# A change to a kernel

A Trainium2 kernel in Tile. Each change is traced through the code before it is run; then its result is given, and at the end why.

## The inputs

From the reference program:

~~~python
D_MODEL = 1024
BATCH = 1
SEQ = 1024
DEPTH = 2
GRID_W = 64
CTX_LEN = 256
HEAD_DIM = 64
Q_BLOCK = 128
WINDOW = 128
ROPE_THETA = 10000.0
EPS = 1e-6
NEG_INF = -1e30
A_Q_HEADS = 8
A_KV_HEADS = 2
A_GROUP = A_Q_HEADS // A_KV_HEADS
B_HEADS = 8
B_Q_RANK = 256
B_KV_RANK = 128
B_NOPE = 64
B_ROPE = 32
B_V = 64
C_Q_HEADS = 8
C_KV_HEADS = 2
C_GROUP = C_Q_HEADS // C_KV_HEADS
D_HEADS = 4
D_V = 2 * HEAD_DIM
EVEN_SIZES = (A_Q_HEADS * HEAD_DIM, A_KV_HEADS * HEAD_DIM, A_KV_HEADS * HEAD_DIM, B_Q_RANK, B_KV_RANK, B_ROPE)
ODD_SIZES = (C_Q_HEADS * HEAD_DIM, C_KV_HEADS * HEAD_DIM, C_KV_HEADS * HEAD_DIM,
             D_HEADS * 2 * HEAD_DIM, D_HEADS * 2 * HEAD_DIM, D_HEADS * D_V)
EVEN_IN = sum(EVEN_SIZES)
ODD_IN = sum(ODD_SIZES)
MIX_WIDTH = A_Q_HEADS * HEAD_DIM + B_HEADS * B_V
FFN_HIDDEN = -(-8 * D_MODEL // (3 * 256)) * 256
N_EVEN = (DEPTH + 1) // 2
N_ODD = DEPTH // 2
kernel_name = "hybrid_diffusion_prefix_trunk"
_drawn_inputs = setup_inputs
def setup_inputs(seed: int = 0) -> dict:
    key = jax.random.key(seed)
    ks = jax.random.split(key, 24)
    D = D_MODEL
    def nrm(k, shape, scale):
        return jax.random.normal(k, shape, jnp.float32) * scale
    return {
        "x": nrm(ks[0], (BATCH, SEQ, D), 1.0),
        "c": nrm(ks[1], (BATCH, D), 1.0),
        "ctx": nrm(ks[2], (BATCH, CTX_LEN, D), 1.0),
        "c_ctx": nrm(ks[3], (D,), 1.0),
        "ada_w": nrm(ks[4], (DEPTH, D, 6 * D), 0.5 * D ** -0.5),
        "ada_b": nrm(ks[5], (DEPTH, 6 * D), 0.02),
        "norm_g": 1.0 + nrm(ks[6], (DEPTH, 4, D), 0.1),
        "ffn_w_in": nrm(ks[7], (DEPTH, D, 2 * FFN_HIDDEN), D ** -0.5),
        "ffn_w_out": nrm(ks[8], (DEPTH, FFN_HIDDEN, D), FFN_HIDDEN ** -0.5),
        "ev_w_in": nrm(ks[9], (N_EVEN, D, EVEN_IN), D ** -0.5),
        "ev_sink": nrm(ks[10], (N_EVEN, A_Q_HEADS), 0.5),
        "ev_q_norm": 1.0 + nrm(ks[11], (N_EVEN, B_Q_RANK), 0.1),
        "ev_w_uq": nrm(ks[12], (N_EVEN, B_Q_RANK, B_HEADS * (B_NOPE + B_ROPE)), B_Q_RANK ** -0.5),
        "ev_kv_norm": 1.0 + nrm(ks[13], (N_EVEN, B_KV_RANK), 0.1),
        "ev_w_ukv": nrm(ks[14], (N_EVEN, B_KV_RANK, B_HEADS * (B_NOPE + B_V)), B_KV_RANK ** -0.5),
        "ev_w_out": nrm(ks[15], (N_EVEN, MIX_WIDTH, D), MIX_WIDTH ** -0.5),
        "od_w_in": nrm(ks[16], (N_ODD, D, ODD_IN), D ** -0.5),
        "od_qk_norm": 1.0 + nrm(ks[17], (N_ODD, 2, HEAD_DIM), 0.1),
        "od_lambda": nrm(ks[18], (N_ODD, 4, HEAD_DIM), 0.1),
        "od_subln": 1.0 + nrm(ks[19], (N_ODD, D_V), 0.1),
        "od_w_out": nrm(ks[20], (N_ODD, MIX_WIDTH, D), MIX_WIDTH ** -0.5),
    }
def setup_inputs(seed=0):
    import zlib
    import numpy as np
    out = dict(_drawn_inputs(seed))
    spreads = {}
    factors = {'ev_sink': 8.0, 'ev_q_norm': 6.746, 'od_qk_norm': 8.0, 'od_subln': 4.178}
    for name, (base, spread) in spreads.items():
        noise = np.random.default_rng([zlib.crc32(name.encode()), seed]).standard_normal(out[name].shape)
        drawn = base * np.exp(spread * noise) if base else spread * noise
        out[name] = __import__('jax').numpy.asarray(drawn.astype(out[name].dtype))
    for name, factor in factors.items():
        out[name] = (out[name] * factor).astype(out[name].dtype)
    return out
~~~

## The kernel

This version passes the check below. Parts that the changes do not touch are left out, as marked.

~~~python
import math
from collections import deque
from contextlib import ExitStack
import numpy as np
import concourse.bass as bass
import concourse.tile as tile
from concourse import mybir
F32 = mybir.dt.float32
F32R = mybir.dt.float32r
I32 = mybir.dt.int32
AF = mybir.ActivationFunctionType
ALU = mybir.AluOpType
AX = mybir.AxisListType
P = 128
D = 1024
KT = D // P
SEQ = 1024
CTX = 256
TOK = SEQ + CTX
HID = 2816
NJ = HID // P
EPS = 1e-6
NEG = -1e30
GRID_W = 64
LAM_INIT = 0.8 - 0.6 * math.exp(-0.3)
# ... lines 26 to 35 stand in the diff
WIDE, CAP = 1, 3.0
PPACE, OPACE, GPACE, FPACE, EPACE, DPACE = 0.3, 0.5, 0.6, 0.3, 0.5, 0.0
CHUNKS = {"a": (0, 512), "b": (512, 512), "c": (1024, 256)}
def f32(ap):
    return ap.bitcast(F32)
class FM:
    def __init__(self, pr, n, dt):
        self.n = n
        self.per = 1024 // n
        self.tiles = [pr.T(dt) for _ in range(KT // self.per)]
    def __getitem__(self, kt):
        o = (kt % self.per) * self.n
        return self.tiles[kt // self.per][:, o:o + self.n]
class Prog:
    def __init__(self, ctx, nc, tc, d, out):
        self.nc, self.tc, self.d, self.out = nc, tc, d, out
        self.cp = ctx.enter_context(tc.tile_pool(name="cp", bufs=1))
        self.sp = ctx.enter_context(tc.tile_pool(name="sp", bufs=24))
        self.tp = ctx.enter_context(tc.tile_pool(name="tp", bufs=44))
        self.up = ctx.enter_context(tc.tile_pool(name="up", bufs=13))
        self.pb = ctx.enter_context(tc.tile_pool(name="pb", bufs=8, space=bass.MemoryType.PSUM))
# ... lines 57 to 62 left out
        self.stored = {}
# ... lines 64 to 68 left out
    def T(self, dt=F32):
        return self.tp.tile([P, 1024], dt, tag="T", name=self.nm("T"))
    def U(self, dt=F32):
        return self.up.tile([P, 512], dt, tag="U", name=self.nm("U"))
# ... lines 73 to 75 left out
        return self.pb.tile([P, 512], F32, tag="b", name=self.nm("b"))
    def dram(self, shape, dt=F32R):
        return self.dp.tile(shape, dt, name=self.nm("scr"))
    def load(self, dst, src):
        self.nc.sync.dma_start(dst, src)
    def spill(self, dst, src):
        self.nc.gpsimd.dma_start(dst, src)
    def tick(self, us=2.0, share=1.0, wide=WIDE):
# ... lines 84 to 88 left out
        while self.credit > 0:
# ... lines 90 to 101 left out
    def long(self, g):
        self.seq.append([g, 0.0])
    def until(self, ready):
        while not ready():
            self.tick(2.0, wide=2)
    def drain(self):
        while self.bg or self.seq:
            self.tick()
    def drain_slow(self):
        while self.slow:
            self.run(self.slow.popleft())
    def defer(self, f, after):
        self.late.append([after, f])
    def age(self):
        for e in self.late:
            e[0] -= 1
        while self.late and self.late[0][0] <= 0:
            self.late.popleft()[1]()
    def flush(self):
        while self.late:
            self.late.popleft()[1]()
    @staticmethod
    def run(gen):
        for _ in gen:
            pass
# ... lines 127 to 146 left out
    def mm3(self, ps, terms):
        n = len(terms)
        for i, (wh, wl, xh, xl) in enumerate(terms):
# ... lines 150 to 152 left out
    def wload(self, src):
        raw = self.T()
        self.load(raw, src)
        return raw
    def wsplit(self, raw, w=1024):
        hi, lo = self.T(F32R), self.T(F32R)
        self.split(raw[:, :w], hi[:, :w], lo[:, :w])
        return hi, lo
    def setup(self):
        nc, d = self.nc, self.d
        self.par = self.cp.tile([P, NPAR], F32, name="par")
        self.load(self.par, d["par"])
        self.ident = self.cp.tile([P, P], F32, name="ident")
        self.load(self.ident, d["ident"])
# ... lines 167 to 173 left out
        self.silc = self.cp.tile([P, KT, 32], F32, name="silc")
# ... lines 175 to 179 left out
    def g_ada(self, l, g, ahead=2):
        nc, d = self.nc, self.d
        ws = {}
        def load(kt):
            ws[kt] = [self.T(), self.T()]
            for i in range(2):
                c0 = g * 2048 + i * 1024
                self.load(ws[kt][i], d["ada_w"][l, kt * P:(kt + 1) * P, c0:c0 + 1024])
        for kt in range(ahead):
            load(kt)
            if ahead < KT:
                yield
        yield
        ps = self.b()
        for kt in range(KT):
            if kt + ahead < KT:
                load(kt + ahead)
            for q in range(4):
                self.mm(ps[32 * q:32 * q + 32, :], self.silc[:, kt, :],
                        ws[kt][q // 2][:, (q % 2) * 512:(q % 2) * 512 + 512], kt == 0, kt == KT - 1)
                yield
            del ws[kt]
        sb = self.U()
        nc.scalar.copy(sb, ps)
        yield
# ... lines 205 to 226 left out
    def rstd(self, acc, n, dim, g=1, eng=None):
# ... lines 228 to 232 left out
        for t in range(nt):
            for i, a in enumerate(acc):
# ... lines 235 to 240 left out
        for _ in range(3):
# ... lines 242 to 246 left out
    def expand(self, cols):
        w = cols.shape[1]
        e = self.U()[:, :w * 64]
# ... lines 250 to 259 left out
    def sq_add(self, acc, x, n, k):
# ... lines 261 to 263 left out
        else:
            t = self.U()
            self.nc.scalar.activation(t[:, :n], x, AF.Square)
            self.tt(a[:, :n], a[:, :n], t[:, :n], ALU.add, eng=(self.nc.gpsimd, self.nc.vector)[k % len(acc)])
    def accs(self, w=1):
        return [self.U() for _ in range(w)]
    def sumsq(self, x, n, kts=KT, w=1):
# ... lines 271 to 274 left out
    def g_modnorm(self, x, n, A, Bv, put, acc=None, w=1):
        nc = self.nc
        if acc is None:
            acc = self.sumsq(x, n, w=w)
            yield -n / 512 * SQW / w
        cols = self.rstd(acc, n, D, eng=nc.vector if w > 1 else None)
        yield -RSW / w
# ... lines 282 to 284 left out
        for kt in range(KT + 1):
            if kt < KT:
                t[kt] = self.U()[:, :n]
                self.stt(t[kt], x[kt], A(kt), rb[:, :n])
# ... lines 289 to 291 left out
            if kt % 2:
                yield n / 512 * MNW
        put((hi, lo))
    def g_residual(self, y, acc, src, G, acc2):
# ... lines 296 to 298 left out
        def fetch(i):
            xs.append(self.T())
            rr = i * y.per * P
            self.load(xs[i].rearrange("p (k n) -> p k n", n=n),
                      src[rr:rr + y.per * P, :].rearrange("(k p) n -> p k n", p=P))
        fetch(0)
        yield -RSW
        rb = self.bcast(cols)
        for i in range(len(y.tiles)):
            if i + 1 < len(y.tiles):
                fetch(i + 1)
            for j in range(y.per):
                kt = i * y.per + j
# ... lines 312 to 315 left out
                if kt % 2:
                    yield n / 512 * RDW
# ... lines 318 to 323 left out
    def load_fm(self, src, c):
        n = CHUNKS[c][1]
        x = FM(self, n, F32)
        for i, t in enumerate(x.tiles):
            r = i * x.per * P
            self.load(t.rearrange("p (k n) -> p k n", n=n),
                      src[r:r + x.per * P, :].rearrange("(k p) n -> p k n", p=P))
        return x
    def store_fm(self, dst, x):
        n = x.n
        for i, t in enumerate(x.tiles):
            r = i * x.per * P
            self.later(lambda dst=dst[r:r + x.per * P, :].rearrange("(k p) n -> p k n", p=P),
                       t=t.rearrange("p (k n) -> p k n", n=n): self.nc.scalar.dma_start(dst, t), SFW)
    def rope(self, q, cos, sin, half, rows=P, n=512):
        mask = [(i + half) % (2 * half) + (i // (2 * half)) * 2 * half for i in range(32)]
        s = self.U()
        self.nc.vector.stream_shuffle(s[:rows, :n], q, mask)
# ... lines 342 to 344 left out
    def tabs(self, which, c, rows=P):
        t0, n = CHUNKS[c]
        ct, st = self.tab[which]
        return ct[:rows, t0:t0 + n], st[:rows, t0:t0 + n]
    def later(self, f, ticks=2):
        def g():
            for _ in range(ticks):
                yield
# ... lines 353 to 355 left out
        self.bg.append(g)
    def split_out(self, q, dst, c, r0, eng=None, done=None):
        t0, n = CHUNKS[c]
        rows = q.shape[0]
        t = self.T(F32R).rearrange("p (x n) -> p x n", x=2)[:rows, :, :n]
        self.nc.scalar.copy(t[:, 0], q)
        self.tt(t[:, 1], q, f32(t[:, 0]), ALU.subtract, eng=eng)
        def move():
            (self.nc.gpsimd if done else self.nc.scalar).dma_start(f32(dst[r0:r0 + rows, :, t0:t0 + n]), f32(t))
# ... lines 365 to 370 left out
    def proj(self, wsrc, order, h, evac, ahead=3):
        return Proj(self, wsrc, order, h, evac, ahead)
    def run_jobs(self, jobs):
        jobs = list(jobs)
        pv = deque()
        jobs[0].load()
        exps = []
        def turn(score, work):
            mx = score() if score else None
            todo = [pv.popleft() for _ in range(min(work, len(pv)))]
# ... lines 381 to 384 left out
            for i, (pre, main) in enumerate(todo):
# ... lines 386 to 390 left out
        for job in jobs:
            starts.append(starts[-1] + job.nslots())
        due = deque()
        for k, job in enumerate(jobs[:-1]):
            due.append((starts[k + 1] + jobs[k + 1].npieces() - 1 + job.delay(), job))
        slot = 0
        for idx, job in enumerate(jobs):
            if idx + 1 < len(jobs):
                jobs[idx + 1].load()
            for pieces, ex in job.s_steps():
                n = len(pieces)
                for i, piece in enumerate(pieces):
                    for e in exps[len(exps) * i // n:len(exps) * (i + 1) // n]:
                        e()
                    if due and due[0][0] <= slot:
                        pv.extend(due.popleft()[1].pv_steps())
                    left = max((due[0][0] if due else starts[-1]) - slot, 1)
                    turn(piece, min(2, (len(pv) + left // 2) // left))
                    slot += 1
                    self.tick()
                exps = ex
        owner = jobs[-1]
        for _, j in due:
            pv.extend(j.pv_steps())
        for e in exps:
            e()
        while self.bg:
            self.tick(0)
        pv.extend(owner.pv_steps())
        while pv:
            turn(None, 1)
            self.tick()
        self.flush()
class Proj:
    def __init__(self, pr, wsrc, order, h, evac, ahead):
        self.pr, self.wsrc, self.order, self.h, self.evac, self.ahead = pr, wsrc, order, h, evac, ahead
        self.first = list(dict.fromkeys(i for i, _ in order))
# ... lines 428 to 433 stand in the diff
            self.raws[i] = self.pr.T()
            self.pr.load(self.raws[i][:, :self.wsrc[i].shape[1]], self.wsrc[i])
# ... lines 436 to 442 stand in the diff
        for k in range(self.ahead):
            self.fetch(k)
# ... lines 445 to 465 stand in the diff
            hi, lo = self.h[c]
            ps = pr.b()
            pr.mm3(ps[:m, :n], [(wh[:, q * m:(q + 1) * m], wl[:, q * m:(q + 1) * m], hi[q], lo[q])
                                for q in range(KT)])
            self.evac(i, c, ps[:m, :n])
            if last[i] == k:
                del self.conv[i]
            pr.tick(n / 100, self.pace)
class Job:
    def __init__(self, pr, nq, full, passes, vt, loadf, epi, sinks=(), local=None, neglam=None, rout=None):
        self.pr, self.nq, self.full = pr, nq, full
        self.passes, self.vt, self.loadf, self.epi = passes, vt, loadf, epi
        self.sinks, self.local, self.neglam, self.rout = sinks, local, neglam, rout
    def load(self):
        if self.loadf:
            self.loadf()
    def npieces(self):
        return 2 if self.local is not None else 3 if self.full else 1
    def nslots(self):
        return self.nq * self.npieces() * (1 if self.neglam is None else 2)
    def delay(self):
        return 0 if self.neglam is None else DLAG * 3
    def s_steps(self):
        pr = self.pr
        self.pb = []
        self.pc = pr.T() if self.local is None else None
# ... lines 492 to 502 left out
    def mms(self, si, qi, kind, a, b):
        pr = self.pr
        s = pr.b()[:, :b - a]
        passes = self.passes(si, qi)
        for pi, (lq, rk) in enumerate(passes):
            pr.mm(s, lq, rk(kind, a, b), pi == 0, pi == len(passes) - 1)
        return s
    def scores(self, si, qi):
        pr, nc = self.pr, self.pr.nc
# ... lines 512 to 515 left out
        parts = (("x", 0, 512), ("x", 512, 1024), ("c", 0, 256)) if self.full else (("c", 0, 256),)
        np_ = len(parts)
        own = {}
        def piece(i):
            s = self.mms(si, qi, *parts[i])
            st.append(s)
# ... lines 522 to 531 left out
        def ex(i):
            kind, a, b = parts[i]
            if i == 0:
# ... lines 535 to 540 left out
                if si == 0:
                    own["x"] = pr.T() if self.full else None
                    self.pb.append(own["x"])
                    own["c"] = self.pc[:, qi * 256:(qi + 1) * 256]
                else:
                    own["x"], own["c"] = pr.T(), pr.U()[:, :256]
# ... lines 547 to 549 left out
            if i == np_ - 1:
                st.clear()
# ... lines 552 to 554 left out
    def combine(self, qi, pb1, pc1, s):
        pr, nc = self.pr, self.pr.nc
# ... lines 557 to 562 left out
        pb, pc = self.pb[qi], self.pc[:, qi * 256:(qi + 1) * 256]
        def rest():
# ... lines 565 to 569 left out
        pr.later(rest, 1)
    def sums(self):
        pr, nc = self.pr, self.pr.nc
# ... lines 573 to 587 left out
        src = self.r[:, 4:4 + self.nq]
# ... lines 589 to 591 left out
        self.pr.nc.vector.reciprocal(out=dst, in_=src)
    def s_local(self, qi):
        pr, nc = self.pr, self.pr.nc
# ... lines 595 to 600 left out
        def local():
            s = self.mms(0, qi, "x", lo * P, lo * P + w)
            pb = pr.T()
            self.pb.append(pb)
            return lambda: nc.vector.tensor_tensor_reduce(
                out=pb[:, 256:256 + w], in0=s, in1=pr.mask[:, mc:mc + w], scale=1.0, scalar=-3.0e38,
# ... lines 607 to 627 left out
    def keys(self):
        if self.local is not None:
            ks = []
            for kt in range(8):
                qs = [q for q in range(self.nq) if abs(self.local + q - kt) <= 1]
                if qs:
                    ks.append((kt, qs[0], qs[-1] + 1))
            return ks + [(8, 0, self.nq), (9, 0, self.nq)]
        return [(kt, 0, self.nq) for kt in (range(10) if self.full else (8, 9))]
    def pv_steps(self):
        pr, nc = self.pr, self.pr.nc
# ... lines 639 to 642 left out
        def tr(j):
# ... lines 644 to 648 left out
            hi, lo = pr.U(F32R), pr.U(F32R)
# ... lines 650 to 679 left out
                pv(j - lag)
            if j == n + lag - 1:
                self.epi(self, st.pop("o"))
        return [(lambda j=j: pre(j), lambda j=j: main(j)) for j in range(n + lag)]
def even_mixer(pr, h, OT, pre_out):
    nc, d = pr.nc, pr.d
    QA, KA, QN, QP, KN, KP = (pr.dram([rows, 2, TOK]) for rows in (512, P, 512, 256, 512, 32))
    tabA = [pr.T(), pr.T()]
    tabB = [pr.T(), pr.T()]
    pr.tab = {"A": tabA, "B": tabB}
    VA = [pr.T(F32R) for _ in range(5)]
    va = lambda kt: VA[kt // 2][:, (kt % 2) * 512:(kt % 2) * 512 + 384]
    cq, cqn, ckvn = {}, {}, {}
    def rope(q, c, which, half, rows=P):
        if c != "c":
            n = CHUNKS[c][1]
            cs, sn = pr.tabs(which, c, rows)
            pr.rope(q, cs, sn, half, rows, n)
    def norm_split(x, kts, n, dim, col, put):
        acc = pr.sumsq(x, n, kts)
        yield
        cols = pr.rstd(acc, n, dim)
        yield
        rb = pr.bcast(cols)
        out = []
        w = kts * n
        if 2 * w <= 1024:
            t = pr.T(F32R)
            his, los = t[:, :w], t[:, w:2 * w]
        else:
            his, los = pr.T(F32R), pr.T(F32R)
        for kt in range(kts):
            hi, lo = his[:, kt * n:(kt + 1) * n], los[:, kt * n:(kt + 1) * n]
            g = pr.par[:, col + kt:col + kt + 1]
            pr.stt(x[kt], x[kt], g, rb[:, :n])
            pr.split(x[kt], hi, lo)
            out.append((hi, lo))
        put(out)
    def evac(i, c, ps):
        t0, n = CHUNKS[c]
        if i < 4:
            q = pr.U()[:, :n]
            nc.scalar.activation(q, ps, AF.Copy, scale=0.125)
            rope(q, c, "A", 16)
            pr.later(lambda: pr.split_out(q, QA, c, i * P))
        elif i == 4:
            q = pr.U()[:, :n]
            nc.scalar.copy(q, ps)
            rope(q, c, "A", 16)
            pr.later(lambda: pr.split_out(q, KA, c, 0))
        elif i == 5:
            v = pr.U()[:, :n]
# ... lines 732 to 735 left out
            for t in range(n // P):
                vt = va(t0 // P + t).rearrange("p (k x) -> p k x", k=2)
# ... lines 738 to 741 left out
        elif i < 8:
            if i == 6:
                t = pr.T()
                cq[c] = [t[:, :n], t[:, n:2 * n]]
            nc.scalar.copy(cq[c][i - 6], ps)
            if i == 7:
                pr.bg.append(norm_split(cq.pop(c), 2, n, 256, C_QN, lambda o: cqn.__setitem__(c, o)))
        elif i == 8:
            x = pr.U()[:, :n]
            nc.scalar.copy(x, ps)
            pr.bg.append(norm_split([x], 1, n, 128, C_KVN, lambda o: ckvn.__setitem__(c, o)))
        else:
            q = pr.U()[:32, :n]
            nc.scalar.copy(q, ps)
            rope(q, c, "B", 8, 32)
            pr.later(lambda: pr.split_out(q, KP, c, 0))
    ws = [d["ev_in"][i] for i in range(9)] + [d["ev_kpe"]]
    lead = (6, 7, 8, 9, 4)
    order = [(i, c) for c in "cab" for i in lead] + [(i, c) for i in (0, 1, 2, 3, 5) for c in "cab"]
    pj = pr.proj(ws, order, h, evac)
    pj.load()
    yield
# ... lines 764 to 779 stand in the diff
            t0, n = CHUNKS[c]
            ps = pr.b()[:, :n]
            q = pr.U()[:, :n]
            if i < 6:
                pr.mm3(ps, [(wq[k][0][:, i * P:(i + 1) * P], wq[k][1][:, i * P:(i + 1) * P],
                             cqn[c][k][0], cqn[c][k][1]) for k in range(2)])
                nc.scalar.activation(q, ps, AF.Copy, scale=sb)
                if i >= 4:
                    rope(q, c, "B", 8)
                ds, r0 = (QN, i * P) if i < 4 else (QP, (i - 4) * P)
            else:
                j = i - 6
                pr.mm3(ps, [(wkv[0][:, j * P:(j + 1) * P], wkv[1][:, j * P:(j + 1) * P], *ckvn[c][0])])
                nc.scalar.copy(q, ps)
                ds, r0 = KN, j * P
            pr.tick(0)
            pr.later(lambda q=q, ds=ds, c=c, r0=r0: pr.split_out(q, ds, c, r0), 1)
    pr.tick(0)
    VB = {}
    for c in "cab":
        t0, n = CHUNKS[c]
        xh, xl = ckvn[c][0]
        for t in range(n // P):
            ps = pr.b()
            s = slice(t * P, (t + 1) * P)
            vh, vl = wkv[0][:, 512:1024], wkv[1][:, 512:1024]
            pr.mm(ps, xh[:, s], vh, True, False)
            pr.mm(ps, xh[:, s], vl, False, False)
            pr.mm(ps, xl[:, s], vh, False, True)
            vb = pr.T(F32R)
            VB[t0 // P + t] = vb
            v4 = vb.rearrange("p (h x) -> p h x", x=256)
            src = ps.rearrange("p (h e x) -> p h e x", e=2, x=64)
            nc.scalar.copy(v4[:, :, 0:64], src[:, :, 0])
            nc.scalar.copy(v4[:, :, 192:256], src[:, :, 1])
            pr.sub(v4[:, :, 64:128], src[:, :, 0], f32(v4[:, :, 0:64]))
            pr.sub(v4[:, :, 128:192], src[:, :, 1], f32(v4[:, :, 192:256]))
# ... lines 817 to 835 stand in the diff
            for r0, src in ((0, nope[hd * 64:hd * 64 + 64]), (64, pe[p0:p0 + 32])):
                r = slice(r0, r0 + src.shape[0])
                for x in range(2):
                    pr.load(f32(t[j + x][r]), f32(src[:, x, 0:SEQ]))
                pr.load(f32(t[4][r, j * 256:(j + 2) * 256].rearrange("p (x n) -> p x n", x=2)),
                        f32(src[:, :, SEQ:TOK]))
        Q["B", hd] = t
    def passes_a(hd, c, i0, qi):
        kt = K["A", hd // 4]
        q = Q["A", hd][c == "c"][:, (i0 + qi) * P:(i0 + qi + 1) * P]
        return [(q, lambda k, a, b, x=x: kt[2][:, x * 256 + a:x * 256 + b] if k == "c" else kt[x][:, a:b])
                for x in range(2)]
    def passes_b(hd, c, i0, qi):
        t = Q["B", hd]
        def lq(j):
            if c == "c":
                return t[4][:96, j * 256 + qi * P:j * 256 + (qi + 1) * P]
            return t[j][:96, (i0 + qi) * P:(i0 + qi + 1) * P]
        def rk(j):
            return lambda k, a, b: t[4][:96, j * 256 + a:j * 256 + b] if k == "c" else t[j][:96, a:b]
        return [(lq(0), rk(2)), (lq(0), rk(3)), (lq(1), rk(2))]
    for p in range(8):
        A = p < 4
        h0 = 2 * (p % 4)
        ps = passes_a if A else passes_b
# ... lines 861 to 867 stand in the diff
        else:
            vt = lambda kt, e, h0=h0: VB[kt][:, (h0 + e) * P:(h0 + e + 1) * P]
            vc = lambda kt, vt=vt: [(vt(kt, 0), "hl", 0, 2), (vt(kt, 1), "hl", 2, 4)]
        jobs.append(Job(pr, 4, False, lambda si, qi, ps=ps, h0=h0: ps(h0 + qi // 2, "c", 0, qi % 2), vc, loadf,
                        pair.epi("c"), [(h0, 0, 2), (h0 + 1, 2, 4)] if A else [], rout=pair.rout("c")))
        for c, i0 in (("a", 0), ("b", 4)):
            for e in range(2):
                jobs.append(Job(pr, 4, not A, lambda si, qi, ps=ps, hd=h0 + e, c=c, i0=i0: ps(hd, c, i0, qi),
                                lambda kt, vt=vt, e=e: [(vt(kt, e), "hl", 0, 4)], None, pair.epi(c, e),
                                [(h0 + e, 0, 4)] if A else [], i0 if A else None, rout=pair.rout(c, e)))
    jobs[-1].loadf = lambda: pr.long(pre_out())
    pr.slow.extend(pr.g_ada(l, g) for l, g in ((0, 1), (0, 2), (1, 0)))
    pr.run_jobs(jobs)
    pr.mask = None
    pr.drain()
class Pair:
    def __init__(self, pr, OT, row):
        self.pr, self.OT, self.row = pr, OT, row
        self.st = {}
    def state(self, c):
# ... lines 888 to 896 left out
    def epi(self, c, e=None):
        pr, nc = self.pr, self.pr.nc
        t0, n = CHUNKS[c]
        def f(job, o):
            st = self.state(c)
            if "t" not in st:
                st["t"] = pr.T()
            mv = st["t"][:, 512:512 + n]
            x = pr.U()
            nc.scalar.copy(x, o)
            for h in (0, 1) if e is None else (e,):
                xh = x[:, h * n:(h + 1) * n] if e is None else x
                a, b = (0, 64) if h == 0 else (64, 0)
                pr.load(mv[a:a + 64], xh[b:b + 64])
                st["x", h] = xh[a:a + 64]
                st["n"] += 1
            if st["n"] == 2:
                pr.defer(lambda: self.fin(c), 5)
        return f
    def fin(self, c):
        pr, nc = self.pr, self.pr.nc
        t0, n = CHUNKS[c]
# ... lines 919 to 925 left out
        def last():
            rb = pr.bcast(e, 2)
            pr.mul(main, main, rb[:, :n])
            pr.defer(lambda: store_out(pr, self.OT, self.row, c, main), 2)
        pr.defer(last, 9)
def store_out(pr, OT, row, c, x):
    def done():
        pr.stored[c] = pr.stored.get(c, 0) + 1
    pr.split_out(x, OT, c, row * P, pr.nc.gpsimd, done)
def odd_mixer(pr, h, OT, pre_out):
    nc, d = pr.nc, pr.d
    QC, KC, QD, KD = (pr.dram([rows, 2, t]) for rows, t in ((512, SEQ), (P, TOK), (512, SEQ), (512, TOK)))
    tabA = [pr.T(), pr.T()]
    pr.tab = {"A": tabA}
    w, s = pr.U(), pr.S()
    pr.load(w[:, 256:512], d["lam"])
# ... lines 942 to 951 left out
    def rope(q, c):
        if c != "c":
            cs, sn = pr.tabs("A", c)
            pr.rope(q, cs, sn, 16, P, CHUNKS[c][1])
    def qknorm(q, c, col, scale, out):
        n = CHUNKS[c][1]
        sq = pr.U()
        nc.scalar.activation(sq[:, :n], q, AF.Square)
        yield
        cols = pr.rstd([sq], n, 64, 2)
        e = pr.expand(cols)
        yield
        yield
# ... lines 965 to 970 left out
        yield
        out()
    def evac(i, c, ps):
        t0, n = CHUNKS[c]
        q = pr.U()[:, :n]
        if i < 4:
            nc.scalar.copy(q, ps)
            pr.bg.append(qknorm(q, c, 0, 0.125, lambda: pr.split_out(q, QC, c, i * P)))
        elif i == 4:
            nc.scalar.copy(q, ps)
            pr.bg.append(qknorm(q, c, 1, 1.0, lambda: pr.split_out(q, KC, c, 0)))
        elif i < 9:
            nc.scalar.activation(q, ps, AF.Copy, scale=0.125)
            rope(q, c)
            pr.later(lambda: pr.split_out(q, QD, c, (i - 5) * P))
        else:
            nc.scalar.copy(q, ps)
            rope(q, c)
            pr.later(lambda: pr.split_out(q, KD, c, (i - 9) * P))
    ws = [d["od_qk"][i] for i in range(13)]
    qorder = lambda i: "ab" if i in (0, 1, 2, 3, 5, 6, 7, 8) else "cab"
    lead = (4, 9, 10, 11)
# ... lines 993 to 1015 stand in the diff
    for c in "cab":
        t0, n = CHUNKS[c]
        hi, lo = h[c]
        for t in range(n // P):
            kt = t0 // P + t
            if kt % 2 == 0:
                VC[kt // 2] = pr.T(F32R)
            VD[kt] = pr.T(F32R)
            s = slice(t * P, (t + 1) * P)
            for hf in range(2):
                ps = pr.b()[:, :320]
                for k in range(KT):
                    wh, wl = wv[hf][k]
                    pr.mm(ps, hi[k][:, s], wh, k == 0, False)
                    pr.mm(ps, hi[k][:, s], wl, False, False)
                    pr.mm(ps, lo[k][:, s], wh, False, k == KT - 1)
                vd = VD[kt][:, hf * 512:(hf + 1) * 512].rearrange("p (h x) -> p h x", h=2)
                src = ps[:, 0:256].rearrange("p (h x) -> p h x", h=2)
                nc.scalar.copy(vd[:, :, 0:128], src)
                pr.sub(vd[:, :, 128:256], src, f32(vd[:, :, 0:128]))
                vc = vcs(kt)[:, hf * 192:(hf + 1) * 192]
                nc.scalar.copy(vc[:, 0:64], ps[:, 256:320])
                nc.scalar.copy(vc[:, 128:192], ps[:, 256:320])
                pr.sub(vc[:, 64:128], ps[:, 256:320], f32(vc[:, 0:64]))
# ... lines 1040 to 1045 stand in the diff
        if h0 % 4 == 0:
            K["C", h0 // 4] = load_dup(pr, KC, (h0 // 4) * 64)
        for e in range(2):
            q = Q["C", h0 + e] = pr.T(F32R)
            pr.load(f32(q), f32(QC[(h0 + e) * 64:(h0 + e + 1) * 64].rearrange("r x n -> x r n")))
    def load_d(hd):
        for s in range(2):
            K["D", hd, s] = load_dup(pr, KD, (2 * hd + s) * 64)
            q = Q["D", hd, s] = pr.T(F32R)
            r0 = (2 * hd + s) * 64
            pr.load(f32(q), f32(QD[r0:r0 + 64].rearrange("r x n -> x r n")))
    for p in range(4):
        pair = Pair(pr, OT, p)
        h0, kv = 2 * p, p // 2
        for c, i0 in (("a", 0), ("b", 4)):
            for e in range(2):
                def passes(si, qi, hd=h0 + e, kv=kv, i0=i0):
                    return stack_passes(Q["C", hd], K["C", kv], i0 + qi)
                def vt(kt, kv=kv, e=e):
                    return [(vcs(kt)[:, kv * 192 + 64 * e:kv * 192 + 64 * e + 128], "hl", 0, 4)]
                jobs.append(Job(pr, 4, True, passes, vt, (lambda h0=h0: load_c(h0)) if c == "a" and e == 0 else None,
                                pair.epi(c, e), rout=pair.rout(c, e)))
    for hd in range(4):
        for c, i0 in (("a", 0), ("b", 4)):
            def passes(si, qi, hd=hd, i0=i0):
                return stack_passes(Q["D", hd, si], K["D", hd, si], i0 + qi)
            def vt(kt, hd=hd):
                return [(VD[kt][:, hd * 256:hd * 256 + 128], "hl", 0, 4),
                        (VD[kt][:, hd * 256 + 128:hd * 256 + 256], "h", 0, 4)]
            def epi(job, o, hd=hd, c=c):
                t, sq = pr.U(), pr.U()
# ... lines 1077 to 1085 left out
                def s3(cols):
                    rb = pr.bcast(cols)
                    pr.stt(t, t, subg, rb)
                    pr.defer(lambda: store_out(pr, OT, 4 + hd, c, t), 2)
                pr.defer(s1, 1)
            jobs.append(Job(pr, 4, True, passes, vt, (lambda hd=hd: load_d(hd)) if c == "a" else (lambda: pr.slow.extend(pr.g_ada(l, g) for l, g in ((1, 1), (1, 2)))) if hd == 0 else None, epi,
                            neglam=neglam))
    jobs[-1].loadf = lambda: pr.long(pre_out())
    pr.run_jobs(jobs)
    pr.drain()
def load_dup(pr, src, r0):
    kt = [pr.T(F32R) for _ in range(3)]
    r = src[r0:r0 + 64]
    for o in (0, 64):
        for x in range(2):
            pr.load(f32(kt[x][o:o + 64]), f32(r[:, x, 0:SEQ]))
        pr.load(f32(kt[2][o:o + 64, 0:512].rearrange("p (x n) -> p x n", x=2)), f32(r[:, :, SEQ:TOK]))
    return kt
def stack_passes(q, kt, i):
    lq = q[:, i * P:(i + 1) * P]
    return [(lq, lambda k, a, b, x=x: kt[2][:, x * 256 + a:x * 256 + b] if k == "c" else kt[x][:, a:b])
            for x in range(2)]
class OutFFN:
    def __init__(self, pr, l, chunks, OT, xsrc, put_x, next_norm, slow=None):
        self.pr, self.l, self.chunks, self.OT = pr, l, chunks, OT
        self.xsrc, self.put_x, self.next_norm, self.slow = xsrc, put_x, next_norm, slow
        self.X1 = pr.dram([D, TOK], F32)
        self.h2, self.y, self.acc, self.oh = {}, {}, {}, {}
        self.raws, self.conv, self.act, self.yacc = {}, {}, {}, {}
        self.first, self.rest = chunks[:-1], chunks[-1]
        ws = [pr.d["w_out"][l, i] for i in range(KT)]
        skew = 3 if len(chunks) > 2 else 0
        order = [(i + (skew if k == 0 else 0), c) for i in range(-skew, KT) for k, c in enumerate(self.first)]
# ... lines 1119 to 1148 stand in the diff
        n = CHUNKS[c][1]
        y = self.y.pop(c)
        acc2 = pr.accs()
        yield from pr.g_residual(y, self.acc.pop(c), self.xsrc(c), pr.vec(pr.der[l], 1, c), acc2)
        pr.store_fm(self.view(self.X1, c), y)
        yield from pr.g_modnorm(y, n, pr.vec(pr.der[l], 2, c), pr.mvec(l, 3, c),
                                lambda o: self.h2.__setitem__(c, o), acc2)
    def evac(self, i, c, ps):
        pr = self.pr
        n = CHUNKS[c][1]
        if i == 0:
            self.y[c], self.acc[c] = FM(pr, n, F32), pr.accs()
        pr.nc.scalar.copy(self.y[c][i], ps)
        pr.sq_add(self.acc[c], self.y[c][i], n, i)
        if i == KT - 1:
            self.oh.pop(c)
            pr.long(self.after(c))
    def fetch(self, kind, j):
        d, l = self.pr.d, self.l
        if j < NJ:
            src = d["ffn_out"][l, j * P:(j + 1) * P, :] if kind == "o" else d["ffn_in"][l, j + NJ * (kind == "u")]
            self.raws[kind, j] = self.pr.wload(src)
    def cv(self, kind, j):
        if j < NJ and (kind, j) in self.raws:
            self.conv[kind, j] = self.pr.wsplit(self.raws.pop((kind, j)))
    def begin(self):
        for k in "gu":
            self.fetch(k, 0)
        for k in "gu":
            self.cv(k, 0)
        for k in "ogu":
            self.fetch(k, k != "o")
    def gu(self, j, c):
        pr = self.pr
# ... lines 1183 to 1185 left out
        for kind in "gu":
            wh, wl = self.conv[kind, j]
            ps[kind] = pr.b()[:, :n]
            pr.mm3(ps[kind], [(wh[:, k * P:(k + 1) * P], wl[:, k * P:(k + 1) * P], hi[k], lo[k])
                              for k in range(KT)])
            pr.tick(n / 100, GPACE if j < 2 else FPACE if j < NJ - 2 else EPACE)
        sg = pr.U()[:, :n]
        pr.nc.scalar.activation(sg, ps["g"], AF.Silu)
        pr.mul(sg, sg, ps["u"])
        ah, al = pr.U(F32R)[:, :n], pr.U(F32R)[:, :n]
        pr.split(sg, ah, al)
        self.act[j, c] = (ah, al)
    def down(self, j, c):
        pr = self.pr
# ... lines 1200 to 1205 left out
        wh, wl = self.conv["o", j]
        y = self.yacc[c]
        for f in range(KT):
# ... lines 1209 to 1218 left out
    def finish(self, c):
        pr = self.pr
# ... lines 1221 to 1223 left out
        yield from pr.g_residual(y, self.acc.pop(c), self.view(self.X1, c), pr.vec(pr.der[self.l], 3, c), acc2)
        self.put_x(c, y)
        if self.next_norm:
            yield from self.next_norm(c, y, acc2)
    def run(self, hook=None):
        pr, first, rest = self.pr, self.first, self.rest
        pr.drain_slow()
        self.p1.run((len(first) * KT - 2, self.p2.start))
        self.p2.run((KT - 3, self.begin))
        if self.slow:
            pr.slow.append(pr.g_ada(*self.slow))
        order = [(j, c) for j in (0, 1) for c in first] + [(j, rest) for j in (0, 1)]
        order += [(j, c) for j in range(2, NJ - 2) for c in self.chunks]
        order += [(j, c) for c in self.chunks for j in (NJ - 2, NJ - 1)]
        started = -1
        for k, (j, c) in enumerate(order):
            pr.until(lambda: c in self.h2)
            if (j, c) == (NJ - 2, self.chunks[0]):
                pr.drain_slow()
            if (j, c) == (NJ - 1, rest) and hook:
                hook()
            if j > started:
                started = j
                self.cv("o", j)
                if j:
                    for kind in "gu":
                        self.fetch(kind, j + 1)
                self.fetch("o", j + 1)
            if k + 1 < len(order) and order[k + 1][0] > started:
                for kind in "gu":
                    self.cv(kind, order[k + 1][0])
            self.gu(j, c)
            if j > 0:
                self.down(j - 1, c)
            if j == NJ - 1:
                self.down(j, c)
                self.h2.pop(c)
                pr.long(self.finish(c))
def program(ctx, nc, tc, d, out):
    pr = Prog(ctx, nc, tc, d, out)
    pr.setup()
    src0 = {"a": d["xT"][:, 0:512], "b": d["xT"][:, 512:1024], "c": d["ctxT"]}
    h0, h1 = {}, {}
    OT0, OT1 = pr.dram([D, 2, TOK]), pr.dram([D, 2, TOK])
    X2 = pr.dram([D, TOK], F32)
    def norm0(c, x):
        return pr.g_modnorm(x, CHUNKS[c][1], pr.vec(pr.der[0], 0, c), pr.mvec(0, 0, c),
                            lambda o: h0.__setitem__(c, o), w=2)
# ... lines 1272 to 1274 left out
    def put2(c, x):
        t0, n = CHUNKS[c]
        if c != "c":
            pr.store_fm(X2[:, t0:t0 + n], x)
    def put3(c, x):
        t0, n = CHUNKS[c]
        pr.store_fm(out[:, t0:t0 + n], x)
    f0 = OutFFN(pr, 0, "cab", OT0, lambda c: src0[c], put2, norm1)
    f1 = OutFFN(pr, 1, "ab", OT1, lambda c: X2[:, CHUNKS[c][0]:CHUNKS[c][0] + CHUNKS[c][1]], put3, None)
    m0 = even_mixer(pr, h0, OT0, f0.g_pre)
    m1 = odd_mixer(pr, h1, OT1, f1.g_pre)
    xs = {"c": pr.load_fm(src0["c"], "c")}
    ada = pr.g_ada(0, 0, KT)
# ... lines 1288 to 1295 left out
    pr.run(ada)
    for g in norms:
        pr.long(g)
    pr.run(m0)
    f0.run(lambda: next(m1))
    pr.run(m1)
    f1.run()
    pr.drain()
def rope_tables(dim, half):
    f = (np.float32(10000.0) ** (-np.arange(half, dtype=np.float32) / np.float32(half))).astype(np.float32)
    t = np.arange(SEQ)
    pos = [(t // GRID_W).astype(np.float32), (t % GRID_W).astype(np.float32)]
    cos, sin = np.zeros((P, SEQ), np.float32), np.zeros((P, SEQ), np.float32)
# ... lines 1309 to 1314 left out
def constants():
# ... lines 1316 to 1318 left out
    mask = np.zeros((P, 384), np.float32)
    mask[:, 0:128] = np.where(k >= q, 0.0, NEG)
    mask[:, 256:384] = np.where(k <= q, 0.0, NEG)
    return {"cosA": cA, "sinA": sA, "cosB": cB, "sinB": sB, "mask": mask, "ident": np.eye(P, dtype=np.float32)}
def columns(w):
    n = w.shape[1] // P
    return np.ascontiguousarray(w.reshape(KT, P, n, P).transpose(2, 1, 0, 3)).reshape(n, P, KT * P)
def layout(i):
    a = {k: np.asarray(v) for k, v in i.items()}
    o = constants()
    o["xT"] = np.ascontiguousarray(a["x"][0].T)
    o["ctxT"] = np.ascontiguousarray(a["ctx"][0].T)
    o["ada_w"] = a["ada_w"]
    par = np.zeros((P, NPAR), np.float32)
    fm = lambda v: v.reshape(-1, P).T
# ... lines 1334 to 1346 left out
    o["ev_kpe"] = np.ascontiguousarray(ev[:, 1152:].reshape(KT, P, 32).transpose(1, 0, 2)).reshape(P, KT * 32)
    uq = a["ev_w_uq"][0].reshape(256, 8, 96)
    o["w_uq"] = np.concatenate([uq[:, :, :64].reshape(256, 512), uq[:, :, 64:].reshape(256, 256)], 1)
    ukv = a["ev_w_ukv"][0].reshape(128, 8, 128)
    o["w_ukv"] = np.concatenate([ukv[:, :, :64].reshape(128, 512), ukv[:, :, 64:].reshape(128, 512)], 1)
# ... lines 1352 to 1358 left out
    o["od_v"] = np.stack([np.ascontiguousarray(v.reshape(KT, P, 320).transpose(1, 0, 2)).reshape(P, KT * 320)
                          for v in halves])
    return o
def kernel(**inputs):
    import concourse.bacc as bacc
    from concourse.bass_utils import run_bass_kernel_spmd
# ... lines 1365 to 1370 left out
    out = nc.dram_tensor("out_0_dram", (D, SEQ), F32, kind="ExternalOutput").ap()
# ... lines 1372 to 1375 left out
    return np.ascontiguousarray(r.results[0]["out_0_dram"].T)[None]
~~~

## The check

Each version is built for the chip and then run in the instruction-level simulator with its race detector on. The run must end, and the outputs must be finite and agree with the reference within bounds. A version can fail by a data race, a semaphore race, a deadlock, NaN or inf, wrong values, a read of memory that it has not written, or a refusal by the build. The simulator fills memory that was never written with NaN and refuses most reads of bytes that still belong to an earlier tile. Tile gives a tile its slot at its first write; tiles of one tag take their slots in the order in which the code first writes them, while other ready work may be reordered; a deadlock over slots is found when the kernel is built.

## Change 1, to the kernel above

~~~diff
--- before.py
+++ after.py
@@ -26,10 +26,16 @@
 C_NG, C_AB, C_QN, C_KVN, C_QK, C_SUB, C_SINK, C_CC = 0, 64, 160, 162, 163, 165, 166, 174
 NPAR = 190
 LAG = 2
+UPK, UPN = 4, 3
+WVK, WVN = 3, 6
+NEAR, ONEAR, N1 = 2, (3, 1), 3
 SPW = 2
 SFW = 2
 ALAG = 3
 DLAG = 2
+UPK, UPN = 4, 3
+WVK, WVN = 3, 6
+NEAR, ONEAR, N1 = 2, (3, 1), 3
 SPW = 2
 SFW = 2
 SQW, RSW, MNW, RDW = 7.0, 4.0, 2.2, 3.2
@@ -428,6 +434,7 @@
         self.raws, self.conv = {}, {}
         self.started = False
         self.pace = PPACE
+        self.near = NEAR
     def fetch(self, k):
         if k < len(self.first):
             i = self.first[k]
@@ -436,7 +443,7 @@
     def cv(self, k):
         if k < len(self.first):
             i = self.first[k]
-            if i not in self.conv:
+            if i in self.raws:
                 self.conv[i] = self.pr.wsplit(self.raws.pop(i), self.wsrc[i].shape[1])
     def load(self):
         self.started = True
@@ -445,21 +452,23 @@
     def start(self):
         if not self.started:
             self.load()
-        self.cv(0)
-    def run(self, mid=None):
+        for i2, _ in self.order[:max(self.near, 1)]:
+            self.cv(self.first.index(i2))
+    def run(self, *mids):
         pr, order = self.pr, self.order
         self.start()
         last = {i: k for k, (i, _) in enumerate(order)}
         seen = 0
         for k, (i, c) in enumerate(order):
             pr.until(lambda: c in self.h)
-            if mid and k == mid[0]:
-                mid[1]()
+            for at, f in mids:
+                if k == at:
+                    f()
             if i in self.first[seen:seen + 1]:
                 seen += 1
                 self.fetch(seen + self.ahead - 1)
-            if k + 1 < len(order) and order[k + 1][0] in self.first[seen:seen + 1]:
-                self.cv(seen)
+            for i2, _ in order[k + 1:k + 1 + self.near]:
+                self.cv(self.first.index(i2))
             wh, wl = self.conv[i]
             m = self.wsrc[i].shape[1] // KT
             n = CHUNKS[c][1]
@@ -764,16 +773,33 @@
     for tl, nm in zip(tabA + tabB, ("cosA", "sinA", "cosB", "sinB")):
         pr.load(tl, d[nm])
     yield
-    pj.run()
+    raw, up = [], []
+    def mid():
+        if not raw:
+            for k, (src, w) in enumerate(((d["w_uq"][0:P], 768), (d["w_uq"][P:2 * P], 768), (d["w_ukv"], 1024))):
+                raw.append((pr.T(), w))
+                pr.load(raw[k][0][:, :w], src)
+    pj.run((len(order) - UPK, mid), (len(order) - 1, lambda: up.extend(pr.wsplit(*raw[k]) for k in range(UPN))))
     for c in "cab":
         h.pop(c)
-    raw = [pr.T(), pr.T(), pr.T()]
-    pr.load(raw[0][:, :768], d["w_uq"][0:P])
-    pr.load(raw[1][:, :768], d["w_uq"][P:2 * P])
-    pr.load(raw[2], d["w_ukv"])
-    wq = [pr.wsplit(raw[k], 768) for k in range(2)]
-    wkv = pr.wsplit(raw[2])
+    up.extend(pr.wsplit(*raw[k]) for k in range(UPN, 3))
+    wq, wkv = up[:2], up[2]
     pr.drain()
+    mask = pr.U()
+    pr.load(mask[:, :384], d["mask"])
+    pr.mask = mask
+    jobs = []
+    K, Q = {}, {}
+    def load_a(hd):
+        kv = hd // 4
+        if hd % 4 == 0:
+            K["A", kv] = load_dup(pr, KA, kv * 64)
+        q = Q["A", hd] = (pr.T(F32R), pr.U(F32R))
+        src = QA[hd * 64:hd * 64 + 64].rearrange("r x n -> x r n")
+        pr.load(f32(q[0]), f32(src[:, :, 0:SEQ]))
+        pr.load(f32(q[1][:, :CTX]), f32(src[:, :, SEQ:TOK]))
+    load_a(0)
+    load_a(1)
     sb = (64 + 32) ** -0.5
     for i in range(10):
         for c in "cab":
@@ -817,19 +843,6 @@
     cqn.clear()
     ckvn.clear()
     pr.tab = None
-    mask = pr.U()
-    pr.load(mask[:, :384], d["mask"])
-    pr.mask = mask
-    jobs = []
-    K, Q = {}, {}
-    def load_a(hd):
-        kv = hd // 4
-        if hd % 4 == 0:
-            K["A", kv] = load_dup(pr, KA, kv * 64)
-        q = Q["A", hd] = (pr.T(F32R), pr.U(F32R))
-        src = QA[hd * 64:hd * 64 + 64].rearrange("r x n -> x r n")
-        pr.load(f32(q[0]), f32(src[:, :, 0:SEQ]))
-        pr.load(f32(q[1][:, :CTX]), f32(src[:, :, SEQ:TOK]))
     def load_b(hd):
         t = [pr.T(F32R) for _ in range(5)]
         for j, nope, pe, p0 in ((0, QN, QP, hd * 32), (2, KN, KP, 0)):
@@ -861,7 +874,8 @@
         pair = Pair(pr, OT, p)
         def loadf(h0=h0, A=A):
             for e in range(2):
-                (load_a if A else load_b)(h0 + e)
+                if not A or h0:
+                    (load_a if A else load_b)(h0 + e)
         if A:
             vt = lambda kt, e, h0=h0: va(kt)[:, (h0 // 4) * 192 + 64 * e:(h0 // 4) * 192 + 64 * e + 128]
             vc = lambda kt, vt=vt: [(vt(kt, 0), "hl", 0, 2), (vt(kt, 1), "hl", 2, 4)]
@@ -993,23 +1007,26 @@
     order = [(i, c) for i in lead for c in "ca"] + [(i, "b") for i in lead] + \
         [(i, c) for i in (12, 0, 1, 2, 3, 5, 6, 7, 8) for c in qorder(i)]
     pj = pr.proj(ws, order, h, evac)
+    pj.near = N1
     pj.load()
     yield
     pj.start()
     for tl, nm in zip(tabA, ("cosA", "sinA")):
         pr.load(tl, d[nm])
-    pj.run()
+    vparts = []
+    def vload(p):
+        k0, k1 = ((0, 3), (3, 6), (6, 8))[p % 3]
+        raw = pr.T()
+        w = (k1 - k0) * 320
+        pr.load(raw[:, :w], d["od_v"][p // 3][:, k0 * 320:k1 * 320])
+        vparts.append(pr.wsplit(raw, w))
+    pj.run((len(order) - WVK, lambda: [vload(p) for p in range(WVN)]))
     pr.drain()
     pr.tab = None
-    wv = []
-    for hf in range(2):
-        parts = []
-        for k0, k1 in ((0, 3), (3, 6), (6, 8)):
-            raw = pr.T()
-            w = (k1 - k0) * 320
-            pr.load(raw[:, :w], d["od_v"][hf][:, k0 * 320:k1 * 320])
-            parts.append(pr.wsplit(raw, w))
-        wv.append([tuple(t[:, (k % 3) * 320:(k % 3) * 320 + 320] for t in parts[k // 3]) for k in range(KT)])
+    for p in range(WVN, 6):
+        vload(p)
+    wv = [[tuple(t[:, (k % 3) * 320:(k % 3) * 320 + 320] for t in vparts[hf * 3 + k // 3]) for k in range(KT)]
+          for hf in range(2)]
     VC = [None] * 5
     VD = {}
     vcs = lambda kt: VC[kt // 2][:, (kt % 2) * 512:(kt % 2) * 512 + 384]
@@ -1040,6 +1057,7 @@
             pr.tick()
         h.pop(c)
     wv.clear()
+    vparts.clear()
     jobs = []
     K, Q = {}, {}
     def load_c(h0):
@@ -1119,30 +1137,30 @@
         self.p1 = pr.proj(ws, [(i, c) for i, c in order if 0 <= i < KT], self.oh, self.evac)
         self.p2 = pr.proj(ws, [(i, self.rest) for i in range(KT)], self.oh, self.evac)
         self.p1.pace = self.p2.pace = OPACE
+        self.p1.near = self.p2.near = ONEAR[l]
     def view(self, t, c):
         t0, n = CHUNKS[c]
         return t[:, t0:t0 + n]
     def load_o(self, c):
         pr = self.pr
-        assert pr.stored[c] == KT
-        pr.stored[c] = 0
         t0, n = CHUNKS[c]
         per = 512 // n
         tiles = []
-        for i in range(KT // per):
-            t = pr.T(F32R)
-            src = self.OT[i * per * P:(i + 1) * per * P, :, t0:t0 + n]
-            for k in range(per):
-                tiles.append(t[:, k * 2 * n:(k + 1) * 2 * n].rearrange("p (x n) -> p x n", x=2))
-                pr.load(f32(tiles[-1]), f32(src[k * P:(k + 1) * P]))
+        for i in range(KT):
+            while pr.stored.get(c, 0) < (KT - 1 if i < KT - 1 else KT):
+                yield -0.1
+            if i % per == 0:
+                t = pr.T(F32R)
+            o = i % per * 2 * n
+            tiles.append(t[:, o:o + 2 * n].rearrange("p (x n) -> p x n", x=2))
+            (pr.load if i < KT - 1 else pr.spill)(f32(tiles[i]), f32(self.OT[i * P:(i + 1) * P, :, t0:t0 + n]))
+        pr.stored[c] = 0
         self.oh[c] = tuple([t[:, x] for t in tiles] for x in range(2))
     def g_pre(self):
         pr = self.pr
         self.p1.start()
         for c in self.chunks:
-            while pr.stored.get(c) != KT:
-                yield -0.1
-            self.load_o(c)
+            yield from self.load_o(c)
             yield 2.0
     def after(self, c):
         pr, l = self.pr, self.l
~~~

### Trace

1. Hunks in order.
 - Constants `UPK, UPN, WVK, WVN, NEAR, ONEAR, N1` are added, twice with the same values.
 - `Proj`: `near` is added, `cv` is guarded by `raws`, `start` and `run` convert up to `near` entries ahead, and `run` takes several `mids` (tag T).
 - `even_mixer`: the `w_uq`/`w_ukv` loads and splits move into `pj.run`. The mask, `load_a(0)` and `load_a(1)` move ahead of the up-projections (tags T and U; DRAM QA, KA). `loadf` skips the first A pair.
 - `odd_mixer`: `near = N1`, and the V weight loads and splits move to three entries before the end of the order. `vparts.clear()` is added.
 - `OutFFN`: `near = ONEAR[l]`, and `load_o` becomes a generator that loads rows 0 to 6 at a stored count of 7 and row 7 at 8, the last through `spill`.

2. Do the duplicated constants differ? Both copies give UPK=4, UPN=3, WVK=3, WVN=6, NEAR=2, ONEAR=(3,1), N1=3, so this has no effect.

3. Can `self.conv[i]` be missing, or converted twice? `cv` now tests `i in self.raws` and pops. In the even order the first entries are (6,c),(7,c): `load` fetches indices 0 to 2 and `start` converts 0 and 1. At k=0, `seen`=1 and index 3 is fetched, then order[1:3] converts index 2. In the layer-0 `p1` the skew gives (0,c),(1,c),(2,c),(3,c),(0,a): `start` converts 0, 1 and 2. At k=0 index 3 is fetched and order[1:4] converts it at once. At k=1, (0,a) comes into view, is not in `raws`, and is skipped while its conv stays. After `del self.conv[i]` no raw remains, so there is no second conversion. The next entry always has index at most `seen`, and fetches reach `seen+2`. Closed for the middle and last trips too, where `order[k+1:k+1+near]` runs short. A repeated `start` finds nothing to pop.

4. Are the even up weights right? The order has 15+15=30 entries. `mid` fires at k=26, (3,b), and loads widths 768, 768 and 1024. At k=29 `up` gets three pairs, and `range(3, 3)` adds none afterwards. `wq = up[:2]` and `wkv = up[2]` have the old forms. Every column read (below 768, below 1024) was written.

5. Do tag T slots suffice at k=29? Slot release follows the last access: the `Q` dict keeps eight five-tile B entries in passing code, which with VB's ten tiles would exceed 44 if a Python reference held a slot. `VA` takes slots only when item 5 writes them. At k=29 the live tiles are h of b 8 (c and a have had their last read), tables at most 4, cqn and ckvn 8, conv 2, raw 3, VA 3, and up to 6 split tiles plus a few spills: about 36. Closed.

6. Does `load_a(0)` read QA or KA too early? Items 0 to 4 all precede the end of `pj.run`. Their `split_out` calls go through `pr.later` into `bg`, and `pr.drain()` stands before `load_a`. The store is therefore traced first, and the dependency on the scratch tile orders the DMAs. The Trainium skill's DMA page demands a completion wait for such a read; Tile supplies it. `load_a(0)` creates K["A",0], and `load_a(1)` needs none. `if not A or h0` skips only the A pair with h0=0; the B pair with h0=0 still loads. The early tiles cost T 5 and U 2, with the mask another U. Through the VB loop T holds roughly VA 5, K/Q 5, ckvn 3, wkv 2 and VB up to 10, with spills; U has ten slots left for `q` and `s`.

7. The odd V weights: the order has 31 entries, and `vload` 0..5 runs at k=28. Live T is h 20, tables 2, conv of 7 and 8 at 4, vparts 12, one raw: 39, plus some spill tiles. That is within 44 with a narrow margin. Is the indexing right? p=0..2 cover k 0–3, 3–6, 6–8 of half 0, and p=3..5 half 1. `vparts[hf * 3 + k // 3]` with `(k % 3) * 320` reaches k=7 at part 2, offset 320, width 640 written. Correct.

8. Can `load_o` read a row not yet stored? Seven stores satisfy rows 0 to 6 only if row 7 is the last to be stored. In even, `Pair` row p rises with the jobs; in odd, rows 0–3 precede 4+hd. `late` is popped only from its front, and consecutive rows of a chunk lie a whole job apart. `done` counts after the move in code that is left out, as the earlier version's equality test also needed. Row 7 waits for 8, then the count returns to 0 before layer 1 stores anything. Offsets: c has n=256, per=2, o=0 or 512; a and b have per=1, o=0. All 2·n columns are written. `self.oh[c]` is set last, so `until` holds.

9. Does the earlier loading overfill T? The last even job's `loadf` runs as job (b, e0) begins. Live: VB 10, Q B6 and B7 10, the previous job's pb and pc 5, the current job's up to 5, pair tile 1, `p1` conv 6, c 4, a 7. By the end of that job code order totals 48, above 44. Is this a cycle? A later pb write waits for a slot, and the oldest releases come from the previous job's PV. That PV needs no T tile. Held PSUM would be about six score tiles and the accumulator, leaving one bank of eight for transposes. Other ready work may be reordered, so the PV can finish and free five tiles. The exact pacing sits in the left-out body of `tick`, so the true overlap cannot be formed.

10. Layer 1 in the same place: VD 10, D3 K/Q 8, pb and pc 10, temporaries about 3, `p1` 4, a 7 gives 42, under 44. The 7 of b come only after the last a row is stored, when the scores are about done and their keys die. Closed.

11. `p2.start` at k=14 and `begin` at k=5: with near 3, conv 6, gate/up 4, raws 3, oh of b 8, y 4, h2 of c 4 and a's residual and norm tiles about 12 give roughly 41. Near the limit, but under it.

12. New DMA operands: `spill` issues a same-dtype DRAM-to-SBUF copy from GpSimd, legal on SWDGE. It shares a tile with a sync load for c, in disjoint columns.

13. Ranking: no misplaced value or unordered access appears. The riskiest access is the early `load_o`; the row order and the count of 8 before row 7 close its data side. The remaining risk is slot pressure at the even tail, where a deadlock at build is possible but not shown. The forecast is a pass, with deadlock as the main alternative.

Verdict before the run: it passes the check (chance of passing: 70 in 100).

### Result

The version deadlocked.

~~~text
DeadlockException: Deadlock detected!
Tile b2176_8399 (needed by I-8400, InstMatmult from kernel.py::152) is waiting for a slot of tag 'b' of pool 'pb' (bufs=8); all of that tag's slots are held by b2143_8285, b2150_8309, b2154_8325, b2158_8339, b2167_8362, b2168_8369, b2172_8381, b2173_8387.
Tile T2120_8228 (needed by I-8361, InstActivation from kernel.py::557) is waiting for a slot of tag 'T' of pool 'tp' (bufs=44); all of that tag's slots are held by T1926_7499, T1927_7500, T1928_7501, T1929_7502, T1930_7503, T1931_7516, T1932_7517, T1933_7518, T1934_7519, T1935_7520, T2063_8012, T2078_8058, T2093_8115, T2106_8169, T2125_8233, T2130_8249, T2131_8250, T2132_8253, T2133_8254, T2134_8257, T2135_8258, T2136_8261, T2137_8264, T2138_8267, T2139_8270, T2141_8280, T2149_8307, T2160_8347, T2161_8349, T2162_8351, T2163_8353, T2164_8355, T2165_8357, T2166_8359, T412_2147, T414_2156, T416_2 [cut]
If the tiles on a line above must be live at the same time, raise bufs= for their tag or give some of them another tag.
  line 1390, in kernel: with tile.TileContext(nc) as tc, ExitStack() as ctx:
~~~

## Trying a fix

Step 9 counted past 44 but trusted the previous job's PV to free slots. T2120 is likely the `pc` of job (b, e0), written by I-8361, an exp. By name spacing, its tag's slots hold 10 `load_b` tiles, 10 VB (list cut after T416), 5 of the previous job (T2063 to T2125), six conv tiles (T2130 to T2135), four of c (T2136 to T2139), T2141, T2149, and seven rows of a (T2160 to T2166): 44. The blocked exp keeps score tiles in PSUM, so b2176 gets no bank; the PV that would free T slots stops too. The change's threshold `KT - 1` let a's seven rows in before I-8361. One repair is to hold these rows until the last job's exps are traced. Gating the count in `load_o` covers both layers and keeps the early rows.

~~~diff
--- before.py
+++ after.py
@@ -379,4 +379,5 @@
     def run_jobs(self, jobs):
         jobs = list(jobs)
+        self.scored = False
         pv = deque()
         jobs[0].load()
@@ -423,4 +424,5 @@
         while self.bg:
             self.tick(0)
+        self.scored = True
         pv.extend(owner.pv_steps())
         while pv:
@@ -1148,5 +1150,5 @@
         tiles = []
         for i in range(KT):
-            while pr.stored.get(c, 0) < (KT - 1 if i < KT - 1 else KT):
+            while pr.stored.get(c, 0) < (KT - 1 if pr.scored and i < KT - 1 else KT):
                 yield -0.1
             if i % per == 0:
~~~

Without a's seven tiles, job (b, e0) peaks near 41: VB 10, keys 10, two jobs 10, pair tile 1, conv 6, c 4. Once `scored` is set, no score needs a T slot and the key tiles are dead; a and b then reach about 42, and the final PV needs no T tile. Row 7 still waits for 8. The risk is a slot fault that this one hid, in the output projection with its wider conversion window or in left-out temporaries. Chance of passing: 73 in 100.

The patched version passed the check.

The run confirms that holding a's rows while the count is seven ends the deadlock, and the check finds no second fault; the patched version was not run on a chip. The gate does not hold the rows until the scores are traced in every case: while `scored` is False the loop falls back to the full count of 8, the condition before the change, and at 8 it loads. Taking T2120 for `pc` guesses at left-out lines, and the owners of the other T slots are read from the spacing of their names and from a list that is cut. The totals 41 and 42 were not measured. The patch cures the fault. It gives up overlap of the early rows with the last scores; the `scored` gate in layer 1 was not tested alone. No other place needs mending.

## Why change 1 failed

The deciding rule is Tile's: tiles of one tag are first written in the order in which the code writes them. A prefetch written earlier therefore keeps its slots ahead of a score output written later, even while the prefetch waits for its last input. Reordering other ready work cannot change that order.

Before the change, `while pr.stored.get(c) != KT` protected these lines: a chunk took no T tile until its count reached 8.

On a chip. The build stops while the instructions are being ordered, so no program exists and nothing reaches a chip.

The trace in hindsight. Step 9 went wrong. It counted 48 T tiles against 44 and then dismissed it: "leaving one bank of eight for transposes. Other ready work may be reordered, so the PV can finish". The free bank was assumed. `piece` allocates a score bank each time, and `ex`, which lets those banks go, was itself waiting for a T slot. That the PV needs no T tile did not help. The step then leaned on `tick`, although its own count and the new threshold of seven already pointed to the build-time deadlock.

Step 8 tested that threshold only for data safety, which holds.

Step 13 named this deadlock as the main alternative but ranked it below a pass. Step 10's count of 42 for layer 1 stays untested, because the patched version gates the early rows there too.

To carry over. When a change lets a prefetch take pool slots before its last input exists, count that tag at the earliest point the new condition allows. If the count exceeds `bufs`, check at least that the work freeing slots needs no slot of any pool, SBUF or PSUM, that is held by work waiting for that tag, and that it is not written behind such waiting work on an engine whose order is fixed.
